# A change to a kernel

A Trainium2 kernel in raw Bass. Each change is traced through the code before it is run; then its result is given, and at the end why.

## The inputs

From the reference program:

~~~python
D_MODEL = 2048
BATCH = 1
SEQ = 256
DEPTH = 1
N_MIXERS = 2
HEAD_DIM = 128
GDN_QK_HEADS = D_MODEL // HEAD_DIM
GDN_V_HEADS = 2 * GDN_QK_HEADS
GDN_CONV = 4
GDN_CHUNK = 64
GDN_DQK = GDN_QK_HEADS * HEAD_DIM
GDN_DV = GDN_V_HEADS * HEAD_DIM
GDN_CONV_CH = 2 * GDN_DQK + GDN_DV
GDN_IN = GDN_CONV_CH + GDN_DV + 2 * GDN_V_HEADS
NSA_Q_HEADS = D_MODEL // HEAD_DIM
NSA_KV_HEADS = NSA_Q_HEADS // 4
NSA_GROUP = NSA_Q_HEADS // NSA_KV_HEADS
N_BRANCH = 3
CMP_LEN = 32
CMP_STRIDE = 16
SLC_LEN = 64
SLC_TOP = 16
WINDOW = 512
NSA_QBLOCK = 64
NSA_DQ = NSA_Q_HEADS * HEAD_DIM
NSA_DKV = NSA_KV_HEADS * HEAD_DIM
NSA_IN = NSA_DQ + 6 * NSA_DKV + NSA_Q_HEADS * N_BRANCH
_FF_RAW = -(-8 * D_MODEL // 3)
D_FF = -(-_FF_RAW // 256) * 256
ROPE_THETA = 10000.0
POS_OFFSET_MAX = 32768
LN_EPS = 1e-5
NORM_EPS = 1e-6
ALPHA_DN = (2 * DEPTH) ** 0.25
BETA_DN = (8 * DEPTH) ** -0.25
CHUNK = 64
CONV_WIDTH = D_MODEL
CONV_K = 3
SSM_WIDTH = D_MODEL // 2
SSM_GROUP = 16
SSM_STATE = 64
def setup_inputs(seed=0):
    out = dict(first_inputs(seed))
    for name, value in second_inputs(seed + 1).items():
        if name != "x":
            out[name + "_2"] = value
    return out
def setup_inputs(seed=0):
    import zlib
    import numpy as np
    out = dict(_drawn_inputs(seed))
    spreads = {}
    factors = {'mod_b': 4.884,
     'ln_b': 3.617,
     'gdn_norm_w': 3.353,
     'norm_g_2': 5.887,
     'a_re_2': 64.0,
     'a_im_2': 64.0,
     'log_dt_2': 64.0,
     'b_re_2': 64.0,
     'b_im_2': 64.0,
     'c_re_2': 64.0,
     'c_im_2': 64.0,
     'b_glu_2': 200.0,
     'final_g_2': 22.039,
     'd_skip_2': 4.817,
     'w_glu_2': 7.005,
     'w_out_b_2': 4.262}
    for name, (base, spread) in spreads.items():
        noise = np.random.default_rng([zlib.crc32(name.encode()), seed]).standard_normal(out[name].shape)
        drawn = base * np.exp(spread * noise) if base else spread * noise
        out[name] = __import__('jax').numpy.asarray(drawn.astype(out[name].dtype))
    for name, factor in factors.items():
        out[name] = (out[name] * factor).astype(out[name].dtype)
    return out
~~~

## The kernel

This version passes the check below. Parts that the changes do not touch are left out, as marked.

~~~python
import math
from contextlib import ExitStack
import concourse.bass as bass
import concourse.mybir as mybir
F32 = mybir.dt.float32
F32R = mybir.dt.float32r
ALU = mybir.AluOpType
ACT = mybir.ActivationFunctionType
P = 128
T = 256
TT = T // P
D = 2048
KD = D // P
NH = 32
NQK = 16
NIT = NQK // 2
VH = 4
# ... lines 18 to 23 left out
EPS = 1e-6
LEVELS = (2, 4, 8, 16, 32)
# ... lines 26 to 29 left out
V_NW, V_BGLU, V_DSK = 512, 513, 521
V_ROWS = (128, 128, 128, 128, 17)
def order(*names):
    return {n: i + 1 for i, n in enumerate(names)}
# ... lines 34 to 42 stand in the diff
NCH = 24
N_GDN = NCH * (NIT + 1)
RING = 3
PAUSE = (3, 4, 23)
# ... lines 47 to 69 left out
MAGIC = 12582912.0
LN2_HI = 0.693359375
LN2_LO = math.log(2.0) - LN2_HI
TURN = (6.28125, 0.0019350051879882812, 2 * math.pi - 6.28125 - 0.0019350051879882812)
# ... lines 74 to 80 stand in the diff
    with ctx:
        def sb(name, shape, dt=F32):
            return ctx.enter_context(nc.sbuf_tensor(name, shape, dt))
        def sem(name):
            return ctx.enter_context(nc.semaphore(name))
        ident = sb("ident", [P, P])
        ones = sb("ones", [P, P])
        mneg = sb("mneg", [P, P])
        m1t = sb("m1t", [P, P])
# ... lines 90 to 96 stand in the diff
        sc1p = sb("sc1p", [P, KD])
        condt = sb("condt", [P, KD])
        x_at = nc.sbuf_base
        xT = sb("xT", [P, KD, T])
# ... lines 101 to 105 left out
        arena_at = nc.sbuf_base
        arena = sb("arena", [P, ARENA])
        at = [0]
        def take(*shape):
            n = 1
            for s in shape:
                n *= s
            v = arena[:, at[0]:at[0] + n]
            at[0] += n
            assert at[0] <= ARENA, at
            names = "abcd"[:len(shape)]
            return v.rearrange(f"p ({' '.join(names)}) -> p {' '.join(names)}",
                               **{k: s for k, s in zip(names[:-1], shape[:-1])}) if len(shape) > 1 else v
        oT = take(NH, T)
# ... lines 120 to 123 left out
        mod_at = [at[0] + 2048 * i for i in range(3)]
        pend = take(8, T)
        zpend = take(VH, T)
        qk = take(4, T)
# ... lines 128 to 130 left out
        tb_at = at[0]
        Tb = take(8, P)
        Xc = Xb.rearrange("p a b -> p (a b)")[:, 0:512].rearrange("p (n t) -> p n t", t=64)
        Ub = take(8, P)
# ... lines 135 to 141 stand in the diff
        mod_at.append(at[0])
        aTb = take(8, P)
        vtok = take(8, P)
        kg_at = at[0]
        kg0 = take(VH, P)
# ... lines 147 to 157 stand in the diff
        sel = rstd[:, 0:1]
        bT = take(T)
# ... lines 160 to 170 stand in the diff
        def split(name, off, n):
            return [over(f"{name}{p}", arena_at + 4 * (off + i * n * T), n, T) for i, p in enumerate("hl")]
        ring = lambda i: wr[:, i, :].rearrange("p (k n) -> p k n", n=512)
        wraw = [ring(i) for i in range(4)]
        A1 = NH * T
        B1 = A1 + TT * D
        B2 = B1 + 8192
        o_s = [over("oh", x_at, NH, T), over("ol", arena_at, NH, T)]
        h_s = [over("hh", h_at, KD, T), over("hl", x_at, KD, T)]
        res = arena[:, A1:B1].rearrange("p (t n) -> p t n", t=TT)
        at[0] = 0
# ... lines 182 to 185 left out
        lnb_at = at[0]
# ... lines 187 to 189 left out
        assert at[0] == A1
        at[0] = B2
# ... lines 192 to 211 left out
        at[0] = -(-at[0] // 8) * 8
# ... lines 213 to 221 left out
        at[0] = 0
# ... lines 223 to 228 left out
        at[0] = B1
# ... lines 230 to 252 left out
        at[0] = 0
# ... lines 254 to 256 left out
        at[0] = gb_at
# ... lines 258 to 275 left out
        pd = [ctx.enter_context(nc.psum_tensor(f"pd{i}", [P, 1024], F32)) for i in range(2)]
# ... lines 277 to 302 left out
        s_pe = sem("s_pe")
        s_v = sem("s_v")
        s_a = sem("s_a")
        s_g = sem("s_g")
# ... lines 307 to 309 left out
        s_v0 = sem("s_v0")
        s_vv, s_aa, s_gg = sem("s_vv"), sem("s_aa"), sem("s_gg")
# ... lines 312 to 369 left out
            def link(ins):
                n[0] += 1
                ins.then_inc(own, 1)
                eng.wait_ge(own, n[0])
# ... lines 374 to 389 left out
        def _(sp):
# ... lines 391 to 395 left out
            def gdn_load(g, c):
# ... lines 397 to 399 left out
                if grp == 0:
                    sp.dma_start(dst[:, :, 0:256], w_in[:, k, bass.ds(g * 256 + GQ, 256)]).then_inc(s_w[c % 4], 16)
                    sp.dma_start(dst[:, :, 256:512], w_in[:, k, bass.ds(g * 256 + GK, 256)]).then_inc(s_w[c % 4], 16)
                else:
                    sp.dma_start(dst, w_in[:, k, bass.ds(g * 512 + (GV if grp == 1 else GZ), 512)]).then_inc(s_w[c % 4], 16)
# ... lines 405 to 493 left out
        def _(pool):
            link, restart = chain(pool, s_gg)
            def mod_load(base, t):
                pool.wait_ge(s_acc, base + (t - 1))
                k = t % 4
                pool.dma_start(mw[t % 2], mod_w[:, 4 * k:4 * k + 4, bass.ds(base * 128 + (t // 4) * 512, 512)])\
                    .then_inc(s_mw[t % 2], 16)
            def low(g, c):
                pool.wait_ge(s_hi, g * NCH + (c + 1))
                nc.gpsimd.tensor_tensor(wl[c % RING][:], wraw[c % 4], wh[c % RING][:].bitcast(F32), ALU.subtract)\
# ... lines 504 to 507 left out
            with nc.allow_non_contiguous_dma("gate weights"):
                pool.dma_start(wba.rearrange("p (k n) -> p k n", k=KD), w_in[:, :, GB:GB + 64]).then_inc(s_wba, 16)
                pool.dma_start(alog[0:NH, 0:1], A["gdn_a_log"].rearrange("a h -> h a")).then_inc(s_wba, 16)
                pool.dma_start(alog[0:NH, 1:2], A["gdn_dt_bias"].rearrange("a h -> h a")).then_inc(s_wba, 16)
            nc.gpsimd.memset(ones[:], 1.0).then_inc(s_cst, 1)
            for c, v in enumerate((EPS, LN_EPS, LN_QSCALE, 1.0)):
                nc.gpsimd.memset(cst[:, c:c + 1], v).then_inc(s_cst, 1)
# ... lines 515 to 517 left out
            for s, m in [(1, m1t)] + list(msk.items()):
# ... lines 519 to 522 left out
                lo, hi = (0, 0) if s == 1 else (s, 2 * s - 1)
                link(nc.gpsimd.memset(v, 1.0))
                link(nc.gpsimd.affine_select(out=v, in_=v, compare_op=ALU.is_ge, fill=0.0, base=-lo,
                                             pattern=[[-2 * s, nb], [0, s]], channel_multiplier=1))
                nc.gpsimd.affine_select(out=v, in_=v, compare_op=ALU.is_ge, fill=0.0, base=hi,
# ... lines 528 to 536 stand in the diff
                    mod_load(it * 8 + 32, t)
                for t in range(1, 22):
                    if o_low and t < 6:
                        o_low(t + 1)
                    low(it + 1, t + 2)
# ... lines 542 to 545 left out
                        low(it + 2, t)
            def o_low(i):
                pool.wait_ge(s_oh, i + 1)
                k = slice(4 * i, 4 * i + 4)
# ... lines 550 to 563 stand in the diff
            restart()
            pool.wait_ge(s_v, NIT * len(VO))
            pool.dma_start(res, A["x"][0].rearrange("(t p) n -> p t n", p=P)).then_inc(s_res, 16)
            for m in braw + craw:
# ... lines 568 to 585 left out
            def tables(j, q):
                p = bass.ds(j * 8 + q, 1)
                c, s = (tabs[q % 2][:, i, :].rearrange("p (a b) -> p a b", a=16) for i in range(2))
                ta, tb_ = (ptmp[:, i, :].rearrange("p (a b) -> p a b", a=16) for i in range(2))
                big = lambda e: e[:, p, :].squeeze(1).unsqueeze(2).broadcast_to([P, 16, 16])
                small = lambda e: e[:, p, :].squeeze(1).unsqueeze(1).broadcast_to([P, 16, 16])
# ... lines 592 to 600 left out
            def row_load(dst, src, sem):
                pool.dma_start(dst, src.unsqueeze(0).broadcast_to([P, D])).then_inc(sem, 16)
# ... lines 603 to 611 left out
            pool.sem_inc(s_tab, 1)
# ... lines 613 to 626 left out
        def _(pe):
            def tr(dst, src):
                n = src.shape[0]
                return nc.tensor.transpose(dst, src, ident[0:n, 0:n])
            pe.wait_ge(s_cst, 1)
            pe.wait_ge(s_c, 16)
            tr(pd[1][:, 0:KD], cstage).then_inc(s_p0, 1)
# ... lines 634 to 676 left out
            pe.sem_inc(s_pk, RING)
            pe.sem_inc(s_ck, 4)
# ... lines 679 to 773 left out
            pe.wait_ge(s_v0, V0["gc"])
            for t, (row, w) in enumerate(((3, 0), (3, 1), (2, 0), (2, 1), (0, 0))):
                m = tr(pd[0][:, 512 + t * NH:512 + (t + 1) * NH], gx[0:NH, row, w * P:(w + 1) * P])
            m.then_inc(s_p0, 1)
            def pdv(i):
                return pd[i][:].rearrange("p (c h t) -> p c h t", c=TT, h=VH)
            def delta(it):
                bp, bv, ba, bg = it * len(PEO), it * len(VO), it * len(AO), it * len(GO)
                def V(name): pe.wait_ge(s_v, bv + VO[name])
# ... lines 783 to 805 stand in the diff
                    for c in range(TT):
                        for h in range(2):
                            m = nc.tensor.matmul(pd[1][:, w * 512 + (c * 2 + h) * P:w * 512 + (c * 2 + h + 1) * P],
                                                 qk[:, 2 + h, c * P:(c + 1) * P],
                                                 qk[:, (2 if w == 0 else 0) + h, c * P:(c + 1) * P],
# ... lines 811 to 816 stand in the diff
                    m = tr(pd[0][:, 512 + h * P:512 + (h + 1) * P], vT[:, h, 0:P])
                m.then_inc(s_pe, 1)
                yield
                V("lm")
                Ac("kg")
# ... lines 822 to 829 left out
                def flip_blocks(bank, src, at):
                    for n in range(8):
                        for b in range(2):
                            r = slice(64 * b, 64 * b + 64)
                            m = nc.tensor.matmul(block(bank, b, slot(n)), src[r, at(n), :], ident[r, r],
# ... lines 835 to 837 left out
                for h in range(VH):
                    col = 512 * (h // 2) + 256 + P * (h % 2)
                    m = tr(pd[0][:, col:col + P], vT[:, h, P:T])
                m.then_inc(s_pe, 1)
                yield
                par = 1
                def x_step(s):
# ... lines 845 to 853 left out
                    m.then_inc(s_pe, 1)
# ... lines 855 to 858 left out
                for s in LEVELS:
# ... lines 860 to 870 left out
                    m.then_inc(s_pe, 1)
# ... lines 872 to 886 left out
                    t.then_inc(s_pe, 1)
# ... lines 888 to 897 left out
                m.then_inc(s_pe, 1)
# ... lines 899 to 901 left out
                def mod_flip(i):
# ... lines 903 to 905 left out
                    m.then_inc(s_pe, 1)
                for h in range(VH):
                    m = nc.tensor.matmul(pd[0][:, h * P:(h + 1) * P], Ub[:, h, :], vtok[:, h, :], start=True, stop=True)
                m.then_inc(s_pe, 1)
# ... lines 910 to 914 left out
                m.then_inc(s_pe, 1)
# ... lines 916 to 918 left out
                m.then_inc(s_pe, 1)
# ... lines 920 to 924 left out
                m.then_inc(s_pe, 1)
# ... lines 926 to 929 left out
                m.then_inc(s_pe, 1)
# ... lines 931 to 935 left out
                m.then_inc(s_pe, 1)
# ... lines 937 to 942 left out
                m.then_inc(s_pe, 1)
# ... lines 944 to 1006 left out
            for t in range(CK_FF):
# ... lines 1008 to 1017 left out
                if t == 4:
                    pe.wait_ge(s_v, NIT * len(VO))
# ... lines 1020 to 1115 left out
            pe.sem_inc(s_yp, 8)
# ... lines 1117 to 1163 left out
        def _(act):
# ... lines 1165 to 1167 left out
            with nc.allow_non_contiguous_dma("small vectors"):
                rows = []
# ... lines 1170 to 1182 left out
                cw = A["gdn_conv_w"][0].rearrange("a (r c) -> (a r) c", c=P)
# ... lines 1184 to 1195 left out
            a(vc[:, 0:512], pd[0][:, 512:1024], ACT.Copy).then_inc(s_a0, 1)
            a(vc[:, 512:V_DSK + 8], pd[1][:, 512:V_DSK + 8], ACT.Copy).then_inc(s_a0, 1)
            def mod_row(s):
                act.wait_ge(s_md, 4 * (s + 1))
                a(acc[:, s % 2, :], pd[0][:, 0:512], ACT.Copy).then_inc(s_mr, 1)
# ... lines 1201 to 1207 left out
            a(wb[0][:, 1024:NWB], wba[:, 0:96], ACT.Copy).then_inc(s_wb1, 1)
            mod_row(1)
            def gh(g, c):
                act.wait_ge(s_w[c % 4], g * 128 + gdn_bytes(g, c))
                act.wait_ge(s_pk, g * NCH + (c + 1))
                a(wh[c % RING][:], wraw[c % 4], ACT.Copy).then_inc(s_hi, 1)
            def h_high(c):
                act.wait_ge(s_h1, c + 1)
                a(h_s[0][:, 4 * c:4 * c + 4, :].rearrange("p a b -> p (a b)"),
                  xT[:, 4 * c:4 * c + 4, :].rearrange("p a b -> p (a b)"), ACT.Copy).then_inc(s_h2, 1)
# ... lines 1218 to 1225 left out
            def gate_logs():
                act.wait_ge(s_p0, 7)
                a(gx[0:NH, 2, :], pd[0][0:NH, 512:512 + T], ACT.Sigmoid).then_inc(s_a0, 1)
# ... lines 1229 to 1232 left out
                a(bT[0:NH], bT[0:NH], ACT.Ln, bias=cst[0:NH, 3:4]).then_inc(s_a0, 1)
                a(alog[0:NH, 2:3], alog[0:NH, 0:1], ACT.Exp).then_inc(s_a0, 1)
            def gate_tokens():
                act.wait_ge(s_p0, 8)
                act.wait_ge(s_v0, V0["gc"])
                a(tk[:, 0:4, :].rearrange("p a b -> p (a b)"), pd[0][:, 512:512 + 4 * NH], ACT.Copy).then_inc(s_a0, 1)
                a(tk[:, 4, :], pd[0][:, 512 + NH:512 + 2 * NH], ACT.Exp).then_inc(s_a0, 1)
                a(tk[:, 6, :], pd[0][:, 512 + 4 * NH:512 + 5 * NH], ACT.Exp).then_inc(s_a0, 1)
            def tap(g, grp):
# ... lines 1242 to 1245 left out
                for n in range(4):
                    a(pend[:, grp * 4 + n, :], pg[grp][:, n * T:(n + 1) * T], ACT.Copy,
                      scale=cwc[:, 3, grp * 4 + n:grp * 4 + n + 1]).then_inc(s_cv, 1)
            def z_out(g):
                act.wait_ge(s_pk, g * NCH + (NCH + RING))
                a(zpend.rearrange("p a b -> p (a b)"), (pd[1] if isinstance(g, int) and g == 0 else pg[0])[:], ACT.Copy)\
                    .then_inc(s_zo, 1)
            def silu_qk(g):
                act.wait_ge(s_cd, g * 2 + 1)
                a(qk.rearrange("p a b -> p (a b)"), pend[:, 0:4, :].rearrange("p a b -> p (a b)"), ACT.Silu).then_inc(s_qk, 1)
            def silu_v(g):
                act.wait_ge(s_cd, g * 2 + 2)
                a(vT.rearrange("p a b -> p (a b)"), pend[:, 4:8, :].rearrange("p a b -> p (a b)"), ACT.Silu).then_inc(s_a, 1)
            def silu_z(g):
                act.wait_ge(s_zo, g + 1)
                a(zt.rearrange("p a b -> p (a b)"), zpend.rearrange("p a b -> p (a b)"), ACT.Silu).then_inc(s_a, 1)
            def delta(it, more):
                bp, bv = it * len(PEO), it * len(VO)
                def PEw(name): act.wait_ge(s_pe, bp + PEO[name])
                def V(name): act.wait_ge(s_v, bv + VO[name])
                def squares(n0):
                    for n in range(n0, n0 + VH):
# ... lines 1268 to 1288 stand in the diff
                par = 1
                for s in LEVELS:
                    PEw(f"u{s}")
                    if s < 32:
                        a(four(Uc).rearrange("p b m t -> p m b t"),
                          pd[par][:, 0:512].rearrange("p (m b t) -> p m b t", b=2, t=64), ACT.Copy).then_inc(s_a, 1)
                    else:
                        for b in range(2):
                            r = slice(64 * b, 64 * b + 64)
                            a(Ub[r, :, r], pd[par][r, 0:512].rearrange("p (n t) -> p n t", t=64), ACT.Copy)
                        a(Uc[0:64, 0:4, :], pd[par][0:64, 512:768].rearrange("p (n t) -> p n t", t=64), ACT.Copy)\
                            .then_inc(s_a, 1)
                    par ^= 1
                    yield
                PEw("v0")
                for h in range(VH):
                    m = a(vn0[:, h, :], pd[0][:, h * P:(h + 1) * P], ACT.Copy, scale=tkc[:, 2, h:h + 1])
                m.then_inc(s_a, 1)
                yield
                PEw("s")
                a(Sb.rearrange("p a b -> p (a b)"), pd[1][:, 0:512], ACT.Copy).then_inc(s_a, 1)
                yield
                PEw("qs")
                for h in range(VH):
                    m = a(ob[:, VH + h, :], pd[0][:, 512 + h * P:512 + (h + 1) * P], ACT.Copy, scale=tkc[:, 4, h:h + 1])
                m.then_inc(s_a, 1)
                V("o0")
                squares(0)
                yield
                PEw("v1")
                for h in range(VH):
                    m = a(vn1[:, h, :], pd[1][:, h * P:(h + 1) * P], ACT.Copy, scale=tkc[:, 3, h:h + 1])
                m.then_inc(s_a, 1)
# ... lines 1322 to 1324 left out
                else:
                    act.wait_ge(s_a, it * len(AO) + AO0 + AO["v1"])
                    act.sem_inc(s_a, 1)
                nc.scalar.preload_act_table_set("natural_log_exp_and_others")
# ... lines 1329 to 1335 stand in the diff
            act.wait_ge(s_v0, V0["cw"])
            gate_logs()
            gh(0, 21)
            gh(0, 22)
# ... lines 1340 to 1375 left out
            def high(j, per, c):
                act.wait_ge(s_w[c % 4], j * (4 * per) + (W_GDN + 16 * (c // 4 + 1)))
                act.wait_ge(s_ck, j * per + (c + 1))
                a(wh[c % 4][:], wraw[c % 4], ACT.Copy).then_inc(s_hc, 1)
# ... lines 1380 to 1387 left out
            def o_high(i):
                k = slice(4 * i, 4 * i + 4)
                a(fl(o_s[0][:, k, :]), fl(oT[:, k, :]), ACT.Copy).then_inc(s_oh, 1)
# ... lines 1391 to 1398 left out
            act.wait_ge(s_v, (NIT - 1) * len(VO) + VO["og"])
            o_high(7)
            def ga1_out():
                act.wait_ge(s_pp, 1)
                a(ga1_row[:, 0:1024], pd[0][:], ACT.Copy, bias=1.0)
                a(ga1_row[:, 1024:D], pd[1][:], ACT.Copy, bias=1.0).then_inc(s_ap, 1)
            def prep0():
                act.wait_ge(s_pp, 2)
                a(fl(prm[:, 0:3, :]), pd[0][:, 0:3 * PAIRS], ACT.Copy).then_inc(s_ap, 1)
                act.wait_ge(s_pp, 3)
                a(BC[:, :, 3, :], pd[1][:].rearrange("p (t s) -> p t s", s=P), ACT.Copy, scale=-1.0).then_inc(s_ap, 1)
            def prep1():
                act.wait_ge(s_pp, 4)
                a(BC[:, :, 2, :], pd[0][:].rearrange("p (t s) -> p t s", s=P), ACT.Copy).then_inc(s_ap, 1)
            def prep2():
                act.wait_ge(s_vx, 2)
                a(prm[:, 8, :], prm[:, 7, :], ACT.Sin)
                a(prm[:, 9, :], prm[:, 7, :], ACT.Sin, scale=0.5).then_inc(s_ap, 1)
                nc.scalar.preload_act_table_set("natural_log_exp_and_others")
            def prep3():
                act.wait_ge(s_pp, 5)
                for c in range(2):
                    a(BC[:, :, c, :], pd[c][:].rearrange("p (t s) -> p t s", s=P), ACT.Copy).then_inc(s_ap, 1)
# ... lines 1422 to 1424 left out
            a(ga2_row[:, 1024:D], pd[1][:], ACT.Copy, bias=1.0).then_inc(s_ap, 1)
            def inv_std(n):
# ... lines 1427 to 1429 left out
                a(rs[:, 0:TT], rs[:, 0:TT], ACT.Exp, scale=-0.5).then_inc(s_rs, 1)
            def lift(n, tmp, scale, bias):
                for c in range(4):
# ... lines 1433 to 1435 left out
                    for k in range(4):
# ... lines 1437 to 1440 left out
                        else:
                            m = a(tmp[c % 2][:, k, :], src, ACT.Identity, scale=scale[:, kk:kk + 1],
                                  bias=bias[:, kk:kk + 1])
# ... lines 1444 to 1457 left out
            for t in range(TT):
# ... lines 1459 to 1464 left out
                a(rs[:, TT + t:TT + t + 1], rs[:, TT + t:TT + t + 1], ACT.Exp, scale=-0.5).then_inc(s_rs, 1)
            lift(1, htmp, vc[:, V_NG:V_NG + KD], None)
            for sem in (s_uz, s_uz, s_za, s_gb):
                act.sem_inc(sem, 1)
            def out_u(j):
                used(j, 16, CK_HYB + 7)
                a(fl(uT[:, bass.ds(j * 4, 4), :]), pg[0][:], ACT.Copy).then_inc(s_uz, 1)
            def out_zb(j):
                used(j, 16, CK_HYB + 15)
                a(fl(zb[:, bass.ds(j * 4, 4), :]), pg[1][:], ACT.Silu).then_inc(s_uz, 1)
            with act.Fori(0, 2) as j:
                stream(j, 16, CK_HYB, 16, {7: lambda: out_u(j), 15: lambda: out_zb(j)})
            def out_v(j):
                used(j, 32, CK_MIX + 7)
                act.wait_ge(s_bg, j + 1)
                a(fl(cgb), pg[0][:], ACT.Copy).then_inc(s_cg, 1)
# ... lines 1481 to 1504 left out
            def out_glu(i):
                used(0, 0, CK_GLU + 4 * i + 3)
                for n in range(4):
                    k = 4 * i + n
                    m = a(glu[:, k, :], (pg[1], pd[1])[i][:, n * T:(n + 1) * T], ACT.Sigmoid,
                          bias=vc[:, V_BGLU + k:V_BGLU + k + 1])
                m.then_inc(s_glu, 1)
            def ya_high(c):
                act.wait_ge(s_yg, 2)
                a(fl(ya_s[0][:, 4 * c:4 * c + 4, :]), fl(yaT[:, 4 * c:4 * c + 4, :]), ACT.Copy).then_inc(s_yah, 1)
# ... lines 1515 to 1531 left out
            act.sem_inc(s_sq, 1)
            act.wait_ge(s_mv, 3)
            link(a(rs[:, 0:TT], mv[:, :, 0], ACT.Ln, scale=1.0 / D, bias=cst[:, 0:1]))
            a(rs[:, 0:TT], rs[:, 0:TT], ACT.Exp, scale=-0.5).then_inc(s_rs, 1)
        @block.vector
        def _(dve):
            v = nc.vector
            link, restart = chain(dve, s_vv)
            stt = v.scalar_tensor_tensor
# ... lines 1541 to 1555 left out
            def hidden_low(c):
                dve.wait_ge(s_h2, c + 1)
                x4, h4, l4 = (b[:, 4 * c:4 * c + 4, :].rearrange("p a b -> p (a b)") for b in (xT, h_s[0], h_s[1]))
                v.tensor_tensor(l4, x4, h4.bitcast(F32), ALU.subtract).then_inc(s_h3, 1)
# ... lines 1560 to 1563 left out
            def mod_half(base, t, half):
                if half == 0:
                    dve.wait_ge(s_mw[t % 2], base * 8 + (16 * (t // 2 + 1) - 8 * 32))
                for k in range(2 * half, 2 * half + 2):
# ... lines 1568 to 1571 left out
                    else:
                        m = stt(out=dst, in0=mw[t % 2][:, k, :], scalar=condt[:, kk:kk + 1], in1=dst,
# ... lines 1574 to 1579 left out
            def gate_weights():
                dve.wait_ge(s_wb1, 1)
                v.tensor_tensor(wb[1][:, 0:1024], wba, wb[0][:, 0:1024].bitcast(F32), ALU.subtract)
                v.tensor_tensor(wb[1][:, 1024:NWB], wba[:, 0:96], wb[0][:, 1024:NWB].bitcast(F32), ALU.subtract)\
                    .then_inc(s_wb2, 1)
            dve.sem_inc(s_low, 4)
            dve.sem_inc(s_acc, 32)
# ... lines 1587 to 1592 left out
            def taps(g):
                link(v.tensor_copy(cwc[:, :, 0:2], cwv[:, :, bass.ds(g * 2, 2)]))
                link(v.tensor_copy(cwc[:, :, 2:4], cwv[:, :, bass.ds(g * 2 + 16, 2)]))
                return v.tensor_copy(cwc[:, :, 4:8], cwv[:, :, bass.ds(g * 4 + 32, 4)])
            taps(0).then_inc(s_v0, 1)
            mod_column(0)
            gate_weights()
            dve.wait_ge(s_cst, N_CST)
# ... lines 1601 to 1607 stand in the diff
            for c in range(4):
                hidden_first(c)
                first_low(6 * c if c < 3 else 17)
                hidden_low(c)
# ... lines 1612 to 1626 left out
            def conv(g, grp):
                for sh in range(1, 4):
                    if sh == 1:
                        dve.wait_ge(s_cv, g * 8 + 4 * grp + 4)
                    for n in range(4):
                        tile = grp * 4 + n
                        m = stt(out=pend[:, tile, sh:T], in0=pg[grp][:, n * T:(n + 1) * T - sh],
# ... lines 1634 to 1640 left out
            def squares(it):
                dve.wait_ge(s_qk, it + 1)
                fq = qk.rearrange("p a b -> p (a b)")
                v.tensor_tensor(sqb, fq, fq, ALU.mult).then_inc(s_sq1, 1)
# ... lines 1645 to 1648 left out
            gxv = lambda r: gx[0:NH, r, :]
            link(stt(out=gxv(1), in0=aT[0:NH], scalar=0.0, in1=bT[0:NH], op0=ALU.max, op1=ALU.add))
            link(v.tensor_scalar(gxv(1), gxv(1), alog[0:NH, 2:3], -1.0, ALU.mult, ALU.mult))
            link(v.memset(gxv(0), 1.0))
# ... lines 1653 to 1660 stand in the diff
                pass
            dve.wait_ge(s_a0, A0["tok"])
            v.tensor_scalar(tk[:, 5, :], tk[:, 4, :], -1.0, None, ALU.mult).then_inc(s_v0, 1)
            def delta(it, mods):
                bp, ba, bv = it * len(PEO), it * len(AO), it * len(VO)
                def PEw(name): dve.wait_ge(s_pe, bp + PEO[name])
                def Ac(name): dve.wait_ge(s_a, ba + AO0 + AO[name])
                def done(m): m.then_inc(s_v, 1)
                restart()
                dve.wait_ge(s_v0, V0["tok"])
                link(v.tensor_copy(tkc, tk[:, :, bass.ds(it * VH, VH)]))
                if mods:
# ... lines 1673 to 1680 stand in the diff
                        n = c * VH + h
                        m = stt(out=dTb[:, n, :], in0=pd[0][:, n * P:(n + 1) * P], scalar=tkc[:, c, h:h + 1], in1=mneg[:],
                                op0=ALU.subtract, op1=ALU.min)
# ... lines 1684 to 1690 stand in the diff
                        m = stt(out=lTb[:, n, :], in0=pd[1][:, b * P:(b + 1) * P], scalar=tkc[:, 2 + c, h:h + 1],
                                in1=dTb[:, n, :], op0=ALU.mult, op1=ALU.mult)
                done(m)
                dve.wait_ge(s_v, bv + VO["lt"])
                for b in range(2):
                    r = slice(64 * b, 64 * b + 64)
                    m = v.tensor_tensor(by_n(four(Uc[r])), heads(lTb[r, :, r]),
                                        m1t[r, 0:64].unsqueeze(1).unsqueeze(1).broadcast_to([64, 4, 2, 64]), ALU.mult)
                done(m)
                for b in range(4):
                    m = v.tensor_tensor(aTb[:, 2 * b:2 * b + 2, :],
                                        pd[1][:, 512 + b * P:512 + (b + 1) * P].unsqueeze(1).broadcast_to([P, 2, P]),
                                        dTb[:, 2 * b:2 * b + 2, :], ALU.mult)
                done(m)
                yield
                PEw("t2")
                done(v.tensor_tensor(heads(Tc), identc.unsqueeze(1).unsqueeze(1).broadcast_to([P, 4, 2, 64]),
                                     by_n(compact(pd[0])), ALU.subtract))
                dve.wait_ge(s_v, bv + VO["lm"])
                done(v.tensor_tensor(Uc, identc.unsqueeze(1).broadcast_to([P, 8, 64]), Uc, ALU.subtract))
                yield
                par = 1
                for s in LEVELS:
                    PEw(f"x{s}")
                    done(v.tensor_tensor(four(Xc), compact(pd[par]),
                                         msk[s][:, 0:64].unsqueeze(1).unsqueeze(1).broadcast_to([P, 2, 4, 64]), ALU.mult))
# ... lines 1717 to 1719 left out
                    done(v.tensor_tensor(heads(Tc), heads(Tc), by_n(compact(pd[par])), ALU.subtract))
# ... lines 1721 to 1723 left out
                PEw("x64")
                done(v.tensor_copy(Xc[:, 0:4, :].rearrange("p a b -> p (a b)"), pd[par][:, 0:256]))
                yield
                PEw("ux64")
                done(v.tensor_scalar(heads(Ub[0:64, :, 64:P]), by_n(compact(pd[1])[0:64]), -1.0, None, ALU.mult))
                yield
                PEw("md0")
                mod_sum(it, 0)
                PEw("o0")
                done(v.tensor_copy(ob[:, 0:VH, :].rearrange("p a b -> p (a b)"), pd[1][:, 512:1024]))
                yield
                PEw("r")
                for h in range(VH):
                    m = stt(out=rhs1[:, h, :], in0=pd[0][:, h * P:(h + 1) * P], scalar=tkc[:, 5, h:h + 1],
                            in1=vtok[:, VH + h, :], op0=ALU.mult, op1=ALU.add)
                done(m)
                yield
                PEw("o1")
                Ac("qs")
                done(v.tensor_tensor(ob[:, VH:8, :].rearrange("p a b -> p (a b)"),
                                     ob[:, VH:8, :].rearrange("p a b -> p (a b)"), pd[0][:, 0:512], ALU.add))
# ... lines 1745 to 1750 stand in the diff
                    squares(it + 1)
                dve.wait_ge(s_v, bv + VO["oz"])
                Ac("rstd")
                done(v.tensor_tensor(oz, oz, rstd.unsqueeze(2).broadcast_to([P, 8, P]), ALU.mult))
                yield
            def mod_sum(it, i):
# ... lines 1757 to 1759 left out
                v.tensor_tensor(modt[:, bass.ds(col, 4)], msum[:, 4 * i:4 * i + 4], vc[:, bass.ds(col + V_MODB, 4)],
                                ALU.add).then_inc(s_v, 1)
            def finish(it):
                dve.wait_ge(s_ot, it + 1)
                v.tensor_scalar(oT[:, bass.ds(it * VH, VH), :].rearrange("p h (c t) -> p c h t", c=TT),
                                pd[1][:].rearrange("p (c h t) -> p c h t", c=TT, h=VH), vc[:, V_NW:V_NW + 1], None,
                                ALU.mult).then_inc(s_v, 1)
# ... lines 1767 to 1787 left out
            v.tensor_tensor(fl(o_s[1][:, 0:4, :]), fl(oT[:, 0:4, :]), fl(o_s[0][:, 0:4, :]).bitcast(F32),
                            ALU.subtract).then_inc(s_osv, 1)
            finish(NIT - 2)
            def low(j, per, c):
                dve.wait_ge(s_hc, j * per + (c + 1))
                v.tensor_tensor(wl[c % 4][:], wraw[c % 4], wh[c % 4][:].bitcast(F32), ALU.subtract).then_inc(s_lc, 1)
# ... lines 1794 to 1801 left out
            dve.sem_inc(s_lc, 4)
# ... lines 1803 to 1811 left out
            v.tensor_tensor(fl(o_s[1][:, 28:32, :]), fl(oT[:, 28:32, :]), fl(o_s[0][:, 28:32, :]).bitcast(F32),
                            ALU.subtract).then_inc(s_osv, 1)
# ... lines 1814 to 1835 left out
            def split_up(n, tmp):
                for c in range(4):
                    dve.wait_ge(s_hx, 4 * n + c + 1)
                    parts(h_s, slice(4 * c, 4 * c + 4), tmp[c % 2]).then_inc(s_hn, 1)
# ... lines 1840 to 1843 left out
            def log_steps():
                dve.wait_ge(s_raw, 48)
                v.tensor_copy(araw[0:PAIRS, 2, :].rearrange("p (g q) -> p g q", g=2),
                              ldraw[0:PAIRS, :].unsqueeze(2).broadcast_to([PAIRS, 2, 64])).then_inc(s_vx, 1)
            def exp(o, x):
# ... lines 1849 to 1898 left out
            def powers():
# ... lines 1900 to 1918 left out
                dve.sem_inc(s_vp, 1)
# ... lines 1920 to 1969 left out
            def hidden_parts(it):
# ... lines 1971 to 1973 left out
                v.tensor_tensor(fl(hg_s[1][:]), pd[0][:], fl(hg_s[0][:]).bitcast(F32), ALU.subtract).then_inc(s_hg, 1)
# ... lines 1975 to 1981 left out
            dve.sem_inc(s_dn, 2)
# ... lines 1983 to 2039 left out
            dve.sem_inc(s_h, 2)
            dve.sem_inc(s_yt, 2)
            for sem in (s_bg, s_ya, s_m, s_ms):
                dve.sem_inc(sem, 1)
# ... lines 2044 to 2057 left out
            def out_ya(j):
                dve.wait_ge(s_za, j + 2)
                dve.wait_ge(s_bg, j + 2)
                v.tensor_tensor(fl(yaT[:, bass.ds(j * 4, 4), :]), fl(cvb), fl(szb), ALU.mult).then_inc(s_ya, 1)
# ... lines 2062 to 2068 left out
            def gelu_parts():
                restart()
                dve.wait_ge(s_gel, 1)
                parts(yb_s, slice(0, 8), yb).then_inc(s_yl, 1)
# ... lines 2073 to 2088 left out
            def out_b(j, per, c, n):
# ... lines 2090 to 2095 left out
                parts(m_s, bass.ds(n * 4, 4), mt).then_inc(s_ms, 1)
# ... lines 2097 to 2136 left out
~~~

## The check

Each version is built for the chip and then run in the instruction-level simulator with its race detector on. The run must end, and the outputs must be finite and agree with the reference within bounds. A version can fail by a data race, a semaphore race, a deadlock, NaN or inf, wrong values, a read of memory that it has not written, or a refusal by the build. The simulator fills memory that was never written with NaN and refuses most reads of bytes that still belong to an earlier tile.

## Change 1, to the kernel above

~~~diff
--- before.py
+++ after.py
@@ -34,9 +34,9 @@
 PEO = order("ssq", "rows", "gram", "ktok", "t2", "x2", "tx2", "u2", "x4", "tx4", "u4", "x8",
             "tx8", "u8", "x16", "tx16", "u16", "x32", "tx32", "u32", "x64", "ux64", "v0", "md0", "s", "o0", "r",
             "qs", "v1", "o1", "md1")
-VO = order("scal", "qkn", "dt", "lt", "lm", "at", "tc", "uc", *[f"{a}{s}" for s in LEVELS for a in ("x", "t")],
-           "x64", "u64", "md0", "o0", "rhs1", "o1", "oz", "md1", "on", "og")
-AO = order("rn", "exp", "kg", "vtok", "z", *[f"u{s}" for s in LEVELS], "v0", "s", "qs", "v1", "qkv", "rstd")
+VO = order("scal", "dt", "lt", "lm", "at", "tc", "uc", *[f"{a}{s}" for s in LEVELS for a in ("x", "t")],
+           "x64", "u64", "md0", "o0", "rhs1", "o1", "oz", "se", "md1", "on", "og")
+AO = order("rn", "exp", "sc", "kg", "vtok", "z", *[f"u{s}" for s in LEVELS], "v0", "s", "qs", "v1", "qkv", "sq", "rstd")
 GO = order("rowm")
 LN_QSCALE = -0.5 * math.log(128.0)
 N_VEC = 12
@@ -74,7 +74,7 @@
 AO0 = 1
 N_CST = 1 + 4 + 1 + 1 + 6
 A0 = {"cond": 1, "vec": 3, "x0": 4, "x3": 7, "beta": 8, "sp": 10, "tok": 13}
-V0 = {"cw": 1, "gc": 2, "tok": 3}
+V0 = {"cw": 1, "gc": 2, "gr": 3, "tok": 4}
 MOD_SEQ = [c + 4 * i for c in range(4) for i in range(2)]
 def build(nc, A, out):
     ctx = ExitStack()
@@ -90,7 +90,7 @@
         masks = sb("masks", [P, 6, P])
         msk = {s: masks[:, i, :] for i, s in enumerate(LEVELS)}
         identc = masks[:, 5, 0:64]
-        pick2 = masks[0:2 * NH, 5, 64:64 + NH]
+        pick2 = masks[:, 5, 64:64 + NH]
         vc = sb("vc", [P, 640])
         modt = sb("modt", [P, 96])
         cst = sb("cst", [P, 4])
@@ -135,7 +135,7 @@
         Tc, Uc = (Tb.rearrange("p a b -> p (a b)")[:, 512 * i:512 * (i + 1)].rearrange("p (n t) -> p n t", t=64)
                   for i in range(2))
         sqb = Xb.rearrange("p a b -> p (a b)")
-        rnb = Tb.rearrange("p a b -> p (a b)")
+        ssb = Tb.rearrange("p a b -> p (a b)")[:, 0:T]
         db_at = at[0]
         dTb = take(8, P)
         lTb = take(8, P)
@@ -147,11 +147,16 @@
         vn0 = take(VH, P)
         vn1, rhs1, ob, oz = kg0, vn0, dTb, lTb
         Sb = take(VH, P)
-        rowm = take(VH, P)
+        rowm_at = at[0]
+        take(VH, P)
         msum = take(8)
-        take(VH * P - 8)
+        lnk = take(TT, 4)
+        sk = take(TT, 4)
+        rk2 = take(TT, 4)
+        epsq = take(TT, 2)
+        take(VH * P - 36)
         tk = take(7, NH)
-        tkc = take(7, VH)
+        tkc = take(8, VH)[:, 0:7, :]
         cwc = take(4, 8)
         ssq = take(8)
         rstd = take(8)
@@ -160,11 +165,14 @@
         aT = take(T)
         wba = arena[:, kg_at:kg_at + 1024]
         wm = [arena[:, o:o + 2048].rearrange("p (k n) -> p k n", n=512) for o in mod_at] + mw
+        gx_at = at[0]
         gx = take(4, T)
         cstage = gx[0:KD, 0, 0:P]
         alog = take(4)
         def over(name, byte, *shape):
             return nc.alloc_sbuf_tensor_at(name, [P, *shape], F32R, offset=byte)
+        rowm = over("rowm", arena_at + 4 * rowm_at, VH, P)
+        gcs = over("gcs", arena_at + 4 * (gx_at + T), T)
         NWB = KD * 64 + 96
         wb = [nc.alloc_sbuf_tensor_at(f"wb{p}", [P, NWB], F32R, offset=arena_at + 4 * n)
               for p, n in (("h", tb_at), ("l", db_at))]
@@ -528,9 +536,9 @@
                                         pattern=[[2 * s, nb], [0, s]], channel_multiplier=-1).then_inc(s_cst, 1)
             def batch(it, o_low=None):
                 restart()
-                rows = gcT[0:2 * NH, 0:P].unsqueeze(1).broadcast_to([2 * NH, VH, P])
-                pick = pick2[:, bass.ds(it * VH, VH)].unsqueeze(2).broadcast_to([2 * NH, VH, P])
-                nc.gpsimd.tensor_tensor(rowm[0:2 * NH], rows, pick, ALU.mult).then_inc(s_g, 1)
+                rows = gcs[:, 0:P].bitcast(F32).unsqueeze(1).broadcast_to([P, VH, P])
+                pick = pick2[:, bass.ds(it * VH, VH)].unsqueeze(2).broadcast_to([P, VH, P])
+                nc.gpsimd.tensor_tensor(rowm[:], rows, pick, ALU.mult).then_inc(s_g, 1)
                 if o_low:
                     o_low(1)
                 for t in range(2):
@@ -550,14 +558,13 @@
                 flat4 = lambda x: x.rearrange("p a b -> p (a b)")
                 nc.gpsimd.tensor_tensor(flat4(o_s[1][:, k, :]), flat4(oT[:, k, :]), flat4(o_s[0][:, k, :]).bitcast(F32),
                                         ALU.subtract).then_inc(s_os, 1)
-            gcT = gx[:, 3, :]
             pool.wait_ge(s_low, 4 + 21)
             for t in range(21, NCH):
                 low(0, t)
             for t in range(RING):
                 low(1, t)
             pool.wait_ge(s_md, 32)
-            pool.wait_ge(s_v0, V0["gc"])
+            pool.wait_ge(s_v0, V0["gr"])
             with pool.Fori(0, NIT - 1) as j:
                 batch(j)
             batch(NIT - 1, o_low)
@@ -783,23 +790,24 @@
                 def Ac(name): pe.wait_ge(s_a, ba + AO0 + AO[name])
                 pe.wait_ge(s_sq1, it + 1)
                 if it:
+                    pe.wait_ge(s_v, bv - len(VO) + VO["o1"])
+                for n in range(4):
+                    m = nc.tensor.matmul(pd[0][32 * n:32 * n + 32, 0:T], ones[:, 0:32], sqb[:, n * T:(n + 1) * T],
+                                         start=True, stop=True)
+                m.then_inc(s_pe, 1)
+                yield
+                Ac("rn")
+                pe.wait_ge(s_g, bg + GO["rowm"])
+                if it:
                     pe.wait_ge(s_v, bv - len(VO) + VO["md1"])
                 else:
                     pe.wait_ge(s_a0, A0["tok"])
-                for n in range(2):
-                    m = nc.tensor.matmul(pd[0][:, n * 512:(n + 1) * 512], ones[:], sqb[:, n * 512:(n + 1) * 512],
-                                         start=True, stop=True)
-                m.then_inc(s_pe, 1)
-                yield
-                Ac("rn")
-                pe.wait_ge(s_g, bg + GO["rowm"])
-                for n in range(2):
-                    r = slice(NH * n, NH * (n + 1))
-                    m = nc.tensor.matmul(pd[0][:, n * 512:(n + 1) * 512], ones[r, :],
+                for n in range(TT):
+                    r = slice(64 * n, 64 * n + 64)
+                    m = nc.tensor.matmul(pd[0][:, n * 512:(n + 1) * 512], ones[r, :].bitcast(F32R),
                                          rowm[r].rearrange("p a b -> p (a b)"), start=True, stop=True)
                 m.then_inc(s_pe, 1)
                 yield
-                V("qkn")
                 if it:
                     pe.wait_ge(s_v, bv)
                 for w in range(2):
@@ -811,6 +819,8 @@
                                                  start=True, stop=True)
                 m.then_inc(s_pe, 1)
                 V("dt")
+                for c in range(TT):
+                    tr(pd[0][:, T + c * P:T + (c + 1) * P], ssb[:, c * P:(c + 1) * P])
                 for h in range(2):
                     tr(pd[0][:, h * P:(h + 1) * P], qk[:, 2 + h, 0:P])
                 for h in range(VH):
@@ -1268,21 +1278,29 @@
                         link(a(Tb[:, n, :], ob[:, n, :], ACT.Square, accum_out=ssq[:, n:n + 1]))
                 restart()
                 PEw("ssq")
-                link(a(rnb, pd[0][:], ACT.Ln, bias=cst[:, 0:1]))
-                link(a(rnb[:, 0:512], rnb[:, 0:512], ACT.Exp, scale=-0.5, bias=cst[:, 2:3]))
-                a(rnb[:, 512:1024], rnb[:, 512:1024], ACT.Exp, scale=-0.5).then_inc(s_a, 1)
+                a(ssb, pd[0][:, 0:T], ACT.Copy).then_inc(s_a, 1)
                 yield
                 V("dt")
                 a(dTb.rearrange("p a b -> p (a b)"), dTb.rearrange("p a b -> p (a b)"), ACT.Exp).then_inc(s_a, 1)
-                yield
                 PEw("ktok")
+                link(a(lnk, pd[0][:, T:2 * T].rearrange("p (c n t) -> p c n t", c=TT, n=4)[:, :, :, 0], ACT.Ln,
+                       bias=cst[:, 0:1]))
+                a(sk, lnk, ACT.Exp, scale=0.5)
+                a(rk2, lnk, ACT.Exp, scale=-1.0).then_inc(s_a, 1)
+                yield
                 for h in range(VH):
                     a(kg0[:, h, :], pd[0][:, (h // 2) * P:(h // 2 + 1) * P], ACT.Copy, scale=tkc[:, 6, h:h + 1])
-                a(vtok[:, 0:VH, :].rearrange("p a b -> p (a b)"), pd[0][:, 512:1024], ACT.Copy).then_inc(s_a, 1)
+                act.wait_ge(s_a, it * len(AO) + AO0 + AO["sc"])
+                for h in range(2):
+                    m = a(vtok[:, 2 * h:2 * h + 2, :].rearrange("p a b -> p (a b)"),
+                          pd[0][:, 512 + h * T:512 + (h + 1) * T], ACT.Copy, scale=sk[:, 0, 2 + h:3 + h])
+                m.then_inc(s_a, 1)
                 yield
                 V("tc")
-                a(vtok[:, VH:8, :].rearrange("p (a b) t -> p a (b t)", a=2),
-                  pd[0][:].rearrange("p (a c) -> p a c", a=2)[:, :, 256:512], ACT.Copy).then_inc(s_a, 1)
+                for h in range(2):
+                    m = a(vtok[:, VH + 2 * h:VH + 2 * h + 2, :].rearrange("p a b -> p (a b)"),
+                          pd[0][:, 512 * h + T:512 * h + 2 * T], ACT.Copy, scale=sk[:, 1, 2 + h:3 + h])
+                m.then_inc(s_a, 1)
                 yield
                 silu_z(it)
                 yield
@@ -1329,7 +1347,9 @@
                 yield
                 V("o1")
                 squares(VH)
-                link(a(rstd, ssq, ACT.Ln, scale=1.0 / P, bias=cst[:, 0:1]))
+                act.sem_inc(s_a, 1)
+                V("se")
+                link(a(rstd, ssq, ACT.Ln, scale=1.0 / P))
                 a(rstd, rstd, ACT.Exp, scale=-0.5).then_inc(s_a, 1)
                 yield
             STEP_AT = (1, 2, 3, 6, 7, 9, 11, 13, 15, 17, 19, 20, 21, 22, 23)
@@ -1601,7 +1621,7 @@
             v.tensor_copy(m1t[64:P, 0:64], m1t[64:P, 64:P])
             v.tensor_copy(identc[0:64], ident[0:64, 0:64])
             v.tensor_copy(identc[64:P], ident[64:P, 64:P])
-            for n in range(2):
+            for n in range(4):
                 v.tensor_copy(pick2[NH * n:NH * (n + 1)], ident[NH * n:NH * (n + 1), NH * n:NH * (n + 1)])
             link(v.tensor_copy(masks[64:P, 0:5, 0:64], masks[64:P, 0:5, 64:P]))
             mod_column(1)
@@ -1653,8 +1673,12 @@
             for c in range(TT):
                 link(v.tensor_tensor_scan(gx[0:NH, 3, c * P:(c + 1) * P], gx[0:NH, 0, c * P:(c + 1) * P],
                                           gx[0:NH, 1, c * P:(c + 1) * P], 0.0, ALU.mult, ALU.add))
-            v.tensor_copy(gx[NH:2 * NH, 3, 0:P], gx[0:NH, 3, P:T])
             v.tensor_scalar(gx[0:NH, 0, 0:P], gx[0:NH, 3, 0:P], -1.0, gx[0:NH, 3, P - 1:P], ALU.mult, ALU.add)\
+                .then_inc(s_v0, 1)
+            link(v.tensor_copy(gcs[0:NH], gxv(3)))
+            v.tensor_tensor(gcs[NH:2 * NH, 0:P], gx[0:NH, 3, 0:P], gcs[0:NH, 0:P].bitcast(F32), ALU.subtract)
+            v.tensor_copy(gcs[2 * NH:3 * NH, 0:P], gcs[0:NH, P:T].bitcast(F32))
+            v.tensor_tensor(gcs[3 * NH:P, 0:P], gx[0:NH, 3, P:T], gcs[0:NH, P:T].bitcast(F32), ALU.subtract)\
                 .then_inc(s_v0, 1)
             squares(0)
             for _ in conv(0, 1):
@@ -1673,8 +1697,6 @@
                     done(taps(it + 1))
                 else:
                     dve.sem_inc(s_v, 1)
-                Ac("rn")
-                done(v.tensor_tensor(qk.rearrange("p a b -> p (a b)"), qk.rearrange("p a b -> p (a b)"), rnb, ALU.mult))
                 PEw("rows")
                 for c in range(TT):
                     for h in range(VH):
@@ -1684,7 +1706,12 @@
                 done(m)
                 yield
                 PEw("gram")
-                Ac("exp")
+                Ac("sc")
+                link(v.tensor_tensor(tkc[:, 2:4, :].rearrange("p c (a b) -> p c a b", a=2),
+                                     tkc[:, 2:4, :].rearrange("p c (a b) -> p c a b", a=2),
+                                     rk2[:, :, 2:4].unsqueeze(3).broadcast_to([P, TT, 2, 2]), ALU.mult))
+                v.tensor_scalar(epsq, pd[0][:, T:2 * T].rearrange("p (c n t) -> p c n t", c=TT, n=4)[:, :, 0:2, 0],
+                                EPS, P * P * EPS, ALU.add, ALU.mult)
                 for c in range(TT):
                     for h in range(VH):
                         n, b = c * VH + h, c * 2 + h // 2
@@ -1745,6 +1772,9 @@
                 dve.wait_ge(s_v, bv + VO["o1"])
                 Ac("z")
                 done(v.tensor_tensor(oz, ob, zt, ALU.mult))
+                Ac("sq")
+                eighth = ssq.rearrange("p (c a b) -> p c a b", c=TT, a=2)
+                done(v.tensor_tensor(eighth, eighth, epsq.unsqueeze(3).broadcast_to([P, TT, 2, 2]), ALU.add))
                 PEw("md1")
                 mod_sum(it, 1)
                 if mods:
~~~

### Trace

1. Hunks in order.
 - Orders: `VO` loses "qkn" and gains "se"; `AO` gains "sc" and "sq".
 - `V0` gains "gr"=3, so "tok"=4.
 - `pick2` covers 128 partitions.
 - `rnb` becomes `ssb` (Tb columns 0:256).
 - `rowm` becomes an F32R overlay; `lnk`, `sk`, `rk2`, `epsq` are carved from the spare area behind `msum`; `tkc` takes 32 floats instead of 28.
 - `gcs` overlays gx row 1 as F32R.
 - Pool `batch` multiplies 128 rows of `gcs` and waits for "gr".
 - PE: ssq becomes four 32-column matmuls into pd[0] bank 0; its md1 wait moves to rows; rows uses K=64 F32R; ktok gains two transposes into pd[0][:, 256:512].
 - ACT: ssb copy, Ln/Exp of transposed sums, scaled vtok, "sq" increment, rstd without bias.
 - DVE: four pick2 copies, gcs split, qk normalisation removed, tkc rows 2:4 scaled, `epsq` read from PSUM, "se" added.

2. Semaphore counts. ACT emits rn (ssb copy), exp, sc (`rk2`), kg, vtok, z, the five u steps, v0, s, qs, v1, qkv, `act.sem_inc(s_a, 1)` as sq, then rstd; this matches `AO`. DVE drops qkn and adds se after oz; this matches `VO`. s_v0 runs taps 1, gc 2, gcs 3, tok 4, matching `V0`. The ACT generator loses the yield after exp and gains one after sc, so `STEP_AT` still sees the same number of steps.

3. Could the moved ktok wait deadlock? ACT now waits `PEw("ktok")` before its yield. PE reaches ktok after rows, gram and `V("dt")`. DVE's dt needs only rows. DVE then waits `Ac("sc")`, which needs ktok and exp, and exp needs dt. The chain has no cycle. "se" waits for "sq", and ACT posts sq before `V("se")`; that order is sound too.

4. Split row sums. `gcs[0:NH]` is linked, then rows 32:64 and 96:128 receive remainders and 64:96 the second chunk's high part. Both inputs of each subtraction start at partition 0. Pool reads after s_v0 reaches 3. For n=0, `r` is 0:64: 32 high rows plus 32 low rows; for n=1, 64:128. The picker is ident's diagonal block in all four quadrants, so column h gets high plus low. Row 1 of gx had its last reader in the linked scan, so the overlay overwrites nothing live; the PE gate transposes take rows 3, 2, 0.

5. Does the algebra hold with unnormalised k and q? With s²=sum k²+EPS, `sk`=s and `rk2`=1/s². v is multiplied by s, and beta (tkc rows 2 and 3) by 1/s². The gram matrix carries s on both sides, so U times the scaled values, times beta/s², gives the old new-values divided by s. Raw k times that restores the old state. The attention output is larger by |q|·sqrt(128). `epsq` = (sum q²+EPS)·128·128·EPS, and the Ln scale of 1/128 makes it 128·EPS·|q|², the right replacement for EPS. Indices: `n` 0,1 are q and 2,3 are k; `rk2[:, :, 2:4]` broadcasts over two value heads, matching `b = c * 2 + h // 2`.

6. Life of `ssb`. ACT writes it after ssq; PE transposes it after `Ac("rn")` was taken for rows. DVE writes `Tc` only after `PEw("t2")`, later on the same PE stream. The new small buffers add 28 floats to msum's 8, 36 in all, and `take(VH * P - 36)` keeps the block at 512. `tkc` adds four floats; `ARENA`'s value is left out, so that total cannot be formed.

7. Early ssq. It writes pd[0] columns 0:256, bank 0. The previous reader shown there is DVE's o1, and PE waits for it. Where `mod_flip(1)` puts its result is in left-out lines, so no fault is charged. Four outputs at partitions 0, 32, 64, 96 are valid column tiles.

8. `ones[r, :].bitcast(F32R)` takes a memset F32 tensor as an F32R operand. The other F32R tensors shown here are written under that type, so a builder rule on the producer is conceivable; the Trainium skill does not say. The value 1.0 is exact.

9. ktok's PSUM readers. One pd tensor is 1024 floats, two banks of 512. Bank 0 after ktok holds k transposes in columns 0:256 and sums in 256:512. PE's own writes follow `V("dt")`, so DVE has finished the row values. ACT reads 256:512 with Ln, then posts sc at `a(rk2, ...).then_inc(s_a, 1)`.

10. What happens after sc? DVE passes `Ac("sc")`, runs the linked tkc multiply, then
 `v.tensor_scalar(epsq, pd[0][:, T:2 * T]...`
 which reads bank 0 on all 128 partitions. ACT passes sc as well and issues
 `a(kg0[:, h, :], pd[0][:, (h // 2) * P:(h // 2 + 1) * P], ...)`
 for h=0..3, reading columns 0:128 twice and 128:256 twice, also bank 0 on all partitions. Is there a wait between them? Within `delta`, ACT's next wait is `act.wait_ge(s_a, ... AO["sc"])`, after the four reads and on its own count. DVE waits for "sc", not "kg". DVE's next increment, lt, comes after epsq, and ACT does not wait for it before kg. Nothing orders the two.

11. Is read against read a conflict? The Trainium skill's PSUM page says any two different engines among TensorE, ScalarE and VectorE on one bank × quadrant collide, ScalarE-read with VectorE-read included, even at disjoint columns, and that readers may get wrong data. Nearby code respects this: second-half vtok waits `V("tc")`, DVE's finished read of pd[0], although PE's t2 alone would show its data ready. The new pair has no such line. Trips it=0, 3 and 7 are identical. DVE has one short linked operation before epsq while ACT has four 128-column copies, so the overlap is likely in time as well as unordered.

12. Remaining neighbours. First-half vtok reads columns 512:1024, bank 1, apart from epsq. PE's t2 waits `V("lm")` and `Ac("kg")`, after both readers. In-place scaling of tkc rows 2:4 is linked before lt, and ACT reads those rows only at v0 and v1.

13. Forecast: values and counts hold; the unordered ACT kg and DVE epsq reads of pd[0] bank 0 should be reported as a bank conflict in the first iteration. The lesser doubts are a builder rule on the F32R bitcast and whether a read-read pair is flagged at all.

Verdict before the run: it fails with a data race (chance of passing: 27 in 100).

### Result

The version failed with a data race.

~~~text
PsumBankConflict: PSUM bank conflict (core 0): DVE READ(pd0) and the earlier Activation READ(pd0) both use PSUM bank 4, partitions 0-31, and nothing orders them: the earlier instruction is Activation instruction #93 and engine DVE is only synchronized with Activation instructions through #88.
Prior Instruction I-18072 : ACT Activation out=[dt.float32@arena_set+27008:[[31900, 128], [1, 128]]] in=[dt.float32@pd0_set+128:[[1024, 128], [1, 128]], 0, dt.float32@arena_set+29435:[[31900, 128], [1, 1]], 0] func=ActivationFunctionType.Copy 
Current Instruction I-20204 : DVE TensorScalarPtr wait:S[s_vv]>=6 out=[dt.float32@arena_set+28704:[[31900, 128], [1, 4]]] in=[dt.float32@pd0_set+256:[[1024, 128], [128, 2], [32, 2]], 0.000001, 0.016384] op0=AluOpType.add reverse0=False op1=AluOpType.mult reverse1=False apply_transpose=False is_tensor_scalar_addr=False is_scalar_tensor_tensor=False is_tensor_tensor_scan=False negate_second_output=False 
~~~

## Trying a fix

Steps 10 and 11 found it: Activation's `kg0` copy (I-18072, `pd0_set+128`) and DVE's `epsq` read (I-20204, `pd0_set+256`) share bank 4; DVE knows Activation only through #88, not #93. ACT can form `epsq` before "sc", removing the second reader without another wait.

~~~diff
--- before.py
+++ after.py
@@ -1286,4 +1286,6 @@
                 link(a(lnk, pd[0][:, T:2 * T].rearrange("p (c n t) -> p c n t", c=TT, n=4)[:, :, :, 0], ACT.Ln,
                        bias=cst[:, 0:1]))
+                a(epsq, pd[0][:, T:2 * T].rearrange("p (c n t) -> p c n t", c=TT, n=4)[:, :, 0:2, 0], ACT.Copy,
+                  scale=P * P * EPS, bias=P * P * EPS * EPS)
                 a(sk, lnk, ACT.Exp, scale=0.5)
                 a(rk2, lnk, ACT.Exp, scale=-1.0).then_inc(s_a, 1)
@@ -1711,6 +1713,4 @@
                                      tkc[:, 2:4, :].rearrange("p c (a b) -> p c a b", a=2),
                                      rk2[:, :, 2:4].unsqueeze(3).broadcast_to([P, TT, 2, 2]), ALU.mult))
-                v.tensor_scalar(epsq, pd[0][:, T:2 * T].rearrange("p (c n t) -> p c n t", c=TT, n=4)[:, :, 0:2, 0],
-                                EPS, P * P * EPS, ALU.add, ALU.mult)
                 for c in range(TT):
                     for h in range(VH):
~~~

Both bank reads now follow ACT's own order, and the later "sc" increment covers `epsq` for DVE. ACT rewrites it next trip only after "se", which follows DVE's last read. No count or space changes; the affine form gives the same value. Remaining risks are the combined immediate scale and bias on Copy, and a hidden conflict between early ssq and the md1 result, whose bank rests on left-out lines. A pass is more likely than not. Chance of passing: 73 in 100.

The patched version passed the check.

The run confirms that `epsq` formed on ACT before "sc" removes the bank conflict and that the feared md1 conflict with the early ssq is not reported; the patched version was not run on a chip. This cures the fault with no wait added. "the affine form gives the same value" holds in algebra, not rounding. DVE loses the `epsq` work and ACT gains one instruction before "sc". `Ac("kg")` before the DVE read is another possible place.

## Why change 1 failed

The rule, from the message and the Trainium skill's PSUM page, is that two engines may not touch one bank × quadrant unordered, reads included. Before the change, DVE's `pd[0]` reads for dt ended before PE's `V("dt")`, and its next one followed `PEw("t2")`, hence `Ac("kg")`.

On a chip, the page measures ScalarE-read with VectorE-read raising `PSUM_COLLISION` and returning wrong data where they overlap; not run here.

The trace in hindsight. The forecast was right, by the true cause. Steps 10 and 11 decided it, and they hold. The result settles step 13's doubt whether a read-read pair is flagged. The patched version keeps `ones[r, :].bitcast(F32R)` from step 8, the early ssq of step 7 and the scaling of step 5, so the build and the check accept them. Step 7 left `mod_flip` open on left-out lines, and step 6 could not total `ARENA`; the pass reports no fault in either. Step 13's "first iteration" is likely, as the message gives no trip.

To carry over. When a change adds a PSUM access on one engine, list every other engine's access to the same bank and partition quadrant that could run beside it, reads and disjoint columns included, and look for a chain of waits that orders each pair.
